# A change to a kernel

A Trainium2 kernel in raw Bass. Each change is traced through the code before it is run; then its result is given, and at the end why.

## The inputs

From the reference program:

~~~python
D_MODEL = 1024
BATCH = 1
SEQ = 1024
DEPTH = 1
HEAD_DIM = 64
N_SB_HEADS = 6
DIL_GROUPS = ((128, 1), (512, 4), (2048, 16))
HG = 2
N_DIL_HEADS = HG * len(DIL_GROUPS)
N_X_HEADS = 4
N_MEM = 256
D_FF = 2816
N_BUCKETS = 32
MAX_DISTANCE = 2048
Q_BLOCK = 128
EPS = 1e-6
N_BRANCH = 3
SB_W = N_SB_HEADS * HEAD_DIM
DIL_W = N_DIL_HEADS * HEAD_DIM
DIL_OUT_W = HG * HEAD_DIM
X_W = N_X_HEADS * HEAD_DIM
IN_COLS = 3 * SB_W + 3 * DIL_W + X_W + N_BRANCH * D_MODEL
kernel_name = "hybrid_gated_stickbreak_dilated_memory_macaron"
_drawn_inputs = setup_inputs
def setup_inputs(seed: int = 0) -> dict:
    key = jax.random.key(seed)
    ks = jax.random.split(key, 24)
    f32 = jnp.float32
    def w(k, shape, fan_in, mult=1.0):
        return jax.random.normal(k, shape, f32) * (mult * fan_in ** -0.5)
    def gain(k, shape):
        return 1.0 + 0.05 * jax.random.normal(k, shape, f32)
    return {
        "x": jax.random.normal(ks[0], (BATCH, SEQ, D_MODEL), f32),
        "mem": jax.random.normal(ks[1], (BATCH, N_MEM, D_MODEL), f32),
        "rel_bias": 0.2 * jax.random.normal(ks[2], (N_BUCKETS, N_DIL_HEADS), f32),
        "ffn1_norm": gain(ks[3], (DEPTH, D_MODEL)),
        "ffn1_w_gu": w(ks[4], (DEPTH, D_MODEL, 2 * D_FF), D_MODEL),
        "ffn1_w_down": w(ks[5], (DEPTH, D_FF, D_MODEL), D_FF),
        "mix_norm": gain(ks[6], (DEPTH, D_MODEL)),
        "mem_norm": gain(ks[7], (DEPTH, D_MODEL)),
        "w_in": w(ks[8], (DEPTH, D_MODEL, IN_COLS), D_MODEL),
        "w_mem_kv": w(ks[9], (DEPTH, D_MODEL, 2 * X_W), D_MODEL),
        "dil_q_gain": gain(ks[10], (DEPTH, HEAD_DIM)),
        "dil_k_gain": gain(ks[11], (DEPTH, HEAD_DIM)),
        "x_q_gain": gain(ks[12], (DEPTH, HEAD_DIM)),
        "x_k_gain": gain(ks[13], (DEPTH, HEAD_DIM)),
        "w_br_sb": w(ks[14], (DEPTH, SB_W, D_MODEL), SB_W),
        "w_br_dil": w(ks[15], (DEPTH, DIL_OUT_W, D_MODEL), DIL_OUT_W),
        "w_br_x": w(ks[16], (DEPTH, X_W, D_MODEL), X_W),
        "w_out": w(ks[17], (DEPTH, D_MODEL, D_MODEL), D_MODEL),
        "ffn2_norm": gain(ks[18], (DEPTH, D_MODEL)),
        "ffn2_w_gu": w(ks[19], (DEPTH, D_MODEL, 2 * D_FF), D_MODEL),
        "ffn2_w_down": w(ks[20], (DEPTH, D_FF, D_MODEL), D_FF),
    }
def setup_inputs(seed=0):
    import zlib
    import numpy as np
    out = dict(_drawn_inputs(seed))
    spreads = {}
    factors = {'rel_bias': 26.037,
     'ffn1_norm': 2.728,
     'mem_norm': 8.0,
     'dil_q_gain': 8.0,
     'dil_k_gain': 8.0,
     'x_q_gain': 8.0,
     'x_k_gain': 8.0,
     'ffn2_norm': 3.089}
    for name, (base, spread) in spreads.items():
        noise = np.random.default_rng([zlib.crc32(name.encode()), seed]).standard_normal(out[name].shape)
        drawn = base * np.exp(spread * noise) if base else spread * noise
        out[name] = jnp.asarray(drawn.astype(out[name].dtype))
    for name, factor in factors.items():
        out[name] = (out[name] * factor).astype(out[name].dtype)
    return out
~~~

## The kernel

This version passes the check below. Parts that the changes do not touch are left out, as marked.

~~~python
from contextlib import ExitStack
import numpy as np
import concourse.bass as bass
from concourse import mybir
P = 128
D = 1024
S = 1024
DT = D // P
FF = 2816
FT = FF // P
MEM = 256
MB = MEM // P
# ... lines 13 to 33 left out
BR_OF = ((0, 3), (3, 4), (4, 6))
BR_TURN = (0, 2, 1)
MERGE = [(0, b) for b in range(3)] + [(1, b) for b in range(3)]
MERGE += [(m, 3 + b) for m in range(2) for b in BR_TURN]
MERGE += [(m, b) for m in range(2, DT) for b in (0, 1, 2, 3, 5, 4)]
FILL = 4
HI_AT = (0, 1, 2, 5, 3, 4)
def merge_count(m, b):
    return MERGE.index((m, b)) + 1
def merge_pair(m, b):
    c = MERGE.index((m, b))
    return 2 if c < FILL else c % 4 if c < FILL + 2 else (0, 1, 3, 2)[(c + 2) % 4]
def merge_free(m, b):
    c, pair = MERGE.index((m, b)), merge_pair(m, b)
    return max((i + 1 for i in range(c) if merge_pair(*MERGE[i]) == pair), default=0)
def merge_unit(m, b):
    if b < 3:
        return U_MERGE + 3 * m + b if m < 2 else U_MERGE + 4 * m + b
    return U_MERGE + 6 + m if m < 2 else U_MERGE + 4 * m + 3
DIL = ((128, 1), (512, 4), (2048, 16))
RES, NAT = 3 * P, 2 * P
DN = 32
TOE = 1408
TOE_KINDS = ((2, 0, 8, 256, 0), (1, 0, 8, 256, 256), (1, -4, 8, 256, 512), (1, 4, 8, 256, 768), (0, 128, 1, 384, 1024))
BIAS_AT = ((0, 0, P), (1, P, P), (2, 2 * P, P), (0, 3 * P, P), (3, 4 * P, P), (1, 5 * P, P), (4, 6 * P, 2 * P))
BIAS_W = 8 * P
F32 = mybir.dt.float32
F32R = mybir.dt.float32r
ALU = mybir.AluOpType
ACT = mybir.ActivationFunctionType
AX = mybir.AxisListType
PROJ = [("norm", MEM), ("norm", MEM), ("turn", MEM), ("turn", MEM)]
PROJ += [("copy", S), ("copy", S), ("turn", S)]
PROJ += [("norm", S)] * 6 + [("turn", S)] * 2
PR_SB, PR_DIL = 4, 7
def count_before(kinds, n):
    return sum(k in kinds for k, _ in PROJ[:n])
def kept_before(n):
    return count_before(("norm",), n) - count_before(("norm",), PR_DIL)
def aux_before(n):
    return count_before(("norm", "turn"), n)
def proj_unit(n):
    return U_MEM[n] if n < PR_SB else U_SB + n - PR_SB if n < PR_DIL else U_DIL + 1 + n - PR_DIL
def proj_pair(n):
    return 2 if n < PR_SB else n - PR_SB if n < PR_SB + 2 else 3 if n < PR_DIL else 2 + (n - PR_DIL) % 2
def proj_from(n):
    return 512 * (n % 2) if n < PR_SB else 0
def aux_pair(n):
    return proj_pair(n) if n >= PR_DIL else 3 if n < PR_SB else 2
PAIR_STEPS, SB_STEPS = 12, 36
def sb_step(s):
    p, i = divmod(s, PAIR_STEPS)
    c, j = (1, 7 - i) if i < 8 else (0, 11 - i)
    return p, c, j, max(j * P - 512 * c, 0)
def on_edge(s):
    return sb_step(s)[2] >= 4 * sb_step(s)[1]
def edges_before(s):
    return sum(on_edge(i) for i in range(s))
def chain_first(s):
    return s % PAIR_STEPS in (0, 8)
def chain_last(s):
    return s % PAIR_STEPS in (7, 11)
def chains_before(s):
    return sum(chain_last(i) for i in range(s))
BESIDE = 9
# ... lines 99 to 108 stand in the diff
    return (s - 28) // 2 if s >= 28 and s % 2 == 0 else None
def is_qk(half):
    return half is not None and half < 12 and half // 2 % 3 < 2
def halves_before(half, kind):
    return sum(kind(i) for i in range(half))
def layer(nc, x, mem, weights, gains, head_gains, rel_bias, consts, onehot, out):
    ctx = ExitStack()
    with ctx:
        base = -(-nc.sbuf_base // 64) * 64
        def at(name, off, shape, dt=F32):
            return nc.alloc_sbuf_tensor_at(name, shape, dt, offset=base + off)
        def sem(name):
            return ctx.enter_context(nc.semaphore(name))
        K = 1024
        XT = 0
        HH, HL = 32 * K, 64 * K
        RAW = 96 * K
        WH, WL = RAW + 4 * K * NRAW, RAW + 4 * K * (NRAW + NW)
        MISC = WL + 4 * K * NW
        AR = MISC + 7936
        xT = at("xT", XT, [P, DT, S])
        h_hi = at("h_hi", HH, [P, DT, S], F32R)
        h_lo = at("h_lo", HL, [P, DT, S], F32R)
        raw = at("raw", RAW, [P, NRAW, 1024])
        w_hi = at("w_hi", WH, [P, NW, 8, P], F32R)
        w_lo = at("w_lo", WL, [P, NW, 8, P], F32R)
        cst = at("cst", MISC, [P, 7, P])
        ident, _, _, ones, head_ones, sb_open, sb_shut = (cst[:, i, :] for i in range(7))
        mkT = at("mkT", MISC + 3584, [P, 2, MEM])
        mv = at("mv", MISC + 3584 + 2048, [P, MB, MEM])
        sm = MISC + 3584 + 4096
        g32 = at("g32", sm, [P, 4, DT])
        small = at("small", sm + 128, [P, 22])
        hg, m_ss, m_rs, x_low, x_den, x_rden = (small[:, i:i + w] for i, w in ((0, 4), (4, MB), (6, MB), (8, 4), (12, 4), (16, 4)))
        eps_d, eps_h = (small[:, i:i + 1] for i in range(20, 22))
        x_nat = at("x_nat", HH, [P, DT, 8, P])
        g_raw = at("g_raw", AR, [P, 4, DT])
        hg_raw = at("hg_raw", AR + 128, [P, 4])
        m_nat = at("m_nat", AR + 8 * K, [P, MB, D])
        m_sq = at("m_sq", AR + 44 * K, [P, D])
        mT = at("mT", AR + 24 * K, [P, DT, MEM])
        oh = at("oh", AR + 56 * K, [33, TOE])
        mT_hi = at("mT_hi", AR + 48 * K, [P, DT, MEM], F32R)
        mT_lo = at("mT_lo", AR + 24 * K, [P, DT, MEM], F32R)
        rel = at("rel", sm + 224, [33, 6])
        toe = at("toe", AR + 62 * K, [2, TOE])
        a_hi = at("a_hi", AR, [P, 2 * GT, S], F32R)
        a_lo = at("a_lo", AR + 16 * K, [P, 2 * GT, S], F32R)
        silu = at("silu", AR + 32 * K, [P, 2, S])
        glu = at("glu", AR + 40 * K, [P, 2, S])
        sq = at("sq", AR + 56 * K, [P, 2, S])
        acc = at("acc", AR + 64 * K, [P, S])
        rB = at("rB", AR + 68 * K, [P, S])
        pr_mem = [at(f"pr_mem{i}", AR + (4 + i) * K, [P, MEM]) for i in range(3)]
        pr_x = [at(f"pr_x{i}", AR + (56 + 4 * i) * K, [P, S]) for i in range(3)]
        sq_full, sq_lo = at("sq_full", XT + 28 * K, [P, S]), at("sq_lo", XT + 28 * K, [P, S], F32R)
        sq_hi = at("sq_hi", AR + 12 * K, [P, S], F32R)
        ones_r, head_r = at("ones_r", MISC + 3 * 512, [P, P], F32R), at("head_r", MISC + 4 * 512, [P, P], F32R)
        acc_hi = [None, at("acc_hi1", AR + 48 * K, [P, S], F32R), at("acc_hi2", AR, [P, S], F32R)]
        acc_lo = at("acc_lo", AR + 64 * K, [P, S], F32R)
        xq_sq_hi = at("xq_sq_hi", AR + 36 * K, [P, 2, 512], F32R)
        xq_kept_last = at("xq_kept_last", AR + 38 * K, [P, 512])
        xq_sq, xq_sq_lo = at("xq_sq", AR + 8 * K, [P, 2, 512]), at("xq_sq_lo", AR + 8 * K, [P, 2, 512], F32R)
# ... lines 172 to 249 left out
        xq_square, xq_sums, xq_kept, xq_ln, xq_rstd, xq_newton, xq_final = (
# ... lines 251 to 269 left out
        def at_turn(k, i, step=BODY):
            return k if i is None else step * i + k
# ... lines 272 to 293 left out
        def sb_weights_of(s):
            if s == SB_STEPS - 1:
# ... lines 296 to 366 left out
        def _(pool):
# ... lines 368 to 391 left out
            for s in range(SB_STEPS):
                if on_edge(s):
                    sb_mask(s)
                if xq_at(s) is not None:
                    xq_square_split(xq_at(s))
# ... lines 397 to 425 left out
        def _(act):
            def split_hi(k, i=None):
                if i is None and k >= UNITS:
# ... lines 429 to 566 left out
            ffn(0, U_LOOP1 - 2 * GT)
            act.preload_act_table_set("natural_log_exp_and_others")
            act.wait_ge(toe_out, 16)
            for hh in range(2):
                act.dma_start(toe_keep[hh], toe_row[hh:hh + 1, :].to_broadcast([P, TOE])).then_inc(toe_spread, 16)
            for k in range(DT):
                act.wait_ge(down_added, DT * (NGRP - 1) + k + 1)
                gain_hi(k, 1)
                square(1, k)
            split_hi(U_SB - 1 + AHEAD)
            sums_hi(1)
            act.wait_ge(h_ready, 16)
            act.wait_ge(sq_done, 16)
            act.dma_start(x_keep[:, :], xT[:, :, :].rearrange("p k s -> p (k s)")).then_inc(x_kept, 16)
            rstd(1)
            def d_evacuate(n):
                w = d_width(n)
                act.wait_ge(d_turned, n + 1)
                after(act, d_pv, n - 2)
                nc.scalar.activation(d_pT[:, n % 3, 0:w], bank(2 + n % 2)[:, 0:w], ACT.Copy).then_inc(d_pT_ready, 1)
            def sb_explog(s):
                l, z = sb_l[:, s % 2, :, sb_step(s)[3]:], sb_scores_of(s)[:, :, sb_step(s)[3]:]
                act.wait_ge(sb_z, s + 1)
                after(act, sb_lo, s - 1)
                nc.scalar.activation(l, z, ACT.Abs).then_inc(sb_abs, 1)
                act.wait_ge(sb_abs, s + 1)
                nc.scalar.activation(l, l, ACT.Exp, scale=-1.0).then_inc(sb_exp, 1)
                after(act, sb_av, s - 3)
                nc.scalar.activation(sb_weights_of(s)[:, :, sb_step(s)[3]:], z, ACT.Copy).then_inc(sb_kept, 1)
                act.wait_ge(sb_exp, s + 1)
                if on_edge(s):
                    act.wait_ge(sb_exp_masked, edges_before(s) + 1)
                nc.scalar.activation(l, l, ACT.Ln, bias=1.0).then_inc(sb_ln, 1)
            def sb_weights(s):
                a = sb_weights_of(s)[:, :, sb_step(s)[3]:]
                act.wait_ge(sb_added, s + 1)
                nc.scalar.activation(a, a, ACT.Exp).then_inc(sb_a_ready, 1)
            def qk_hi(half):
                b, cols = half_of(half)
                act.wait_ge(bs_copied, half + 1)
                nc.scalar.activation(qk_tile(half, 0), pr_x[b % 3][:, cols], ACT.Copy).then_inc(qk_hi_done, 1)
            def xq_squares(q):
                b, cols = half_of(12 + q)
                act.wait_ge(bs_copied, 12 + q + 1)
                after(act, xq_sums, q - 1)
                nc.scalar.activation(xq_sq[:, (q + 1) % 2, :], x_q[:, b - 6, cols], ACT.Square).then_inc(xq_square, 1)
                nc.scalar.activation(xq_sq_hi[:, (q + 1) % 2, :], x_q[:, b - 6, cols], ACT.Square).then_inc(xq_square_hi, 1)
            def xq_factor(q):
                cols = half_of(q)[1]
                act.wait_ge(xq_kept, q + 1)
                after(act, xq_final, q - 1)
                nc.scalar.activation(pr_x[1][:, cols], xq_sums_kept(q), ACT.Ln, bias=eps_h[:, 0:1]).then_inc(xq_ln, 1)
                act.wait_ge(xq_ln, q + 1)
                nc.scalar.activation(pr_x[1][:, cols], pr_x[1][:, cols], ACT.Exp, scale=-0.5).then_inc(xq_rstd, 1)
                act.wait_ge(xq_rstd, 2 * q + 1)
                nc.scalar.activation(pr_x[0][:, cols], pr_x[1][:, cols], ACT.Square).then_inc(xq_rstd, 1)
            projections(PR_SB, PR_DIL)
            act.wait_ge(x_kept, 16)
            sb_explog(0)
            sb_explog(1)
            for s in range(SB_STEPS):
                if s:
# ... lines 629 to 636 stand in the diff
                    xq_squares(xq_at(s + 2))
                if xq_at(s) in (0, 1, 2):
                    xq_factor(xq_at(s))
            sb_weights(SB_STEPS - 1)
            def x_exp(n):
                act.wait_ge(xa_low, n + 1)
                after(act, xa_turned, 2 * n)
                for b in range(4):
                    nc.scalar.activation(x_p[:, b, :], ps[:, 0, b * MEM:(b + 1) * MEM], ACT.Exp, bias=x_low[:, b:b + 1], scale=-1.0,
                                         accum_out=x_den[:, b:b + 1]).then_inc(xa_exp, 1)
            x_exp(0)
            for n in range(9):
                p = PR_DIL + n
                if n == 1:
                    act.wait_ge(xq_final, 4)
                if n == 0:
                    split_hi(proj_unit(p) + AHEAD)
                    xq_factor(3)
                if n < 8:
                    for b in range(MB):
                        act.wait_ge(xa_turned, 2 * n + b + 1)
                        after(act, xa_pv, n)
                        nc.scalar.activation(x_pT[:, b, :], ps[:, 1, 512 * b:512 * b + 512], ACT.Copy).then_inc(xa_pT, 1)
                if n:
                    proj_square(p - 1)
                if 0 < n < 8:
                    split_hi(proj_unit(p) + AHEAD)
                if n + 1 < 8:
                    x_exp(n + 1)
                if n:
                    proj_keep(p - 1)
                if n:
                    proj_rstd(p - 1)
            for n in range(DN):
                w = d_width(n)
                act.wait_ge(d_biased, n + 1)
                nc.scalar.activation(d_p[:, n % 3, 0:w], d_p[:, n % 3, 0:w], ACT.Exp, bias=d_stat(0, n), scale=-1.0,
                                     accum_out=d_stat(1, n)).then_inc(d_exp, 1)
                if n:
                    d_evacuate(n - 1)
                if n % 8 == 0:
                    split_hi(U_MERGE + n // 8 + AHEAD)
            d_evacuate(DN - 1)
            def o_hi(i):
                nc.scalar.activation(oM_hi[:, HI_AT[i], :], o_tile(i), ACT.Copy).then_inc(o_hi_done, 1)
            def gate_sigmoid(m, b):
                act.wait_ge(mg_taken, merge_count(m, b))
                nc.scalar.activation(gate_tile(m, b), gate_tile(m, b), ACT.Sigmoid).then_inc(gate_done, 1)
            split_hi(merge_unit(1, 1) + AHEAD)
            act.wait_ge(d_gaps, 2)
            nc.scalar.activation(d_w[:].rearrange("p g h c -> p (g h c)"), d_w[:].rearrange("p g h c -> p (g h c)"),
                                 ACT.Exp).then_inc(d_weighed, 1)
            act.wait_ge(d_pv, DN)
            for i in (0, 1, 2, 4, 5):
                o_hi(i)
            split_hi(merge_unit(1, 2) + AHEAD)
            for b in range(3):
                gate_sigmoid(0, b)
            for b in range(2):
                gate_sigmoid(1, b)
            act.wait_ge(d_o, 1)
            o_hi(3)
# ... lines 699 to 738 left out
        def _(dve):
            def split_lo(k, i=None):
                if i is None and k >= UNITS:
# ... lines 742 to 958 left out
            def sb_softplus(s):
                a = sb_step(s)[3]
                l, hi, lo = sb_l[:, s % 2, :, a:], sp_hi[:, s % 2, :, a:], sp_lo[:, s % 2, :, a:]
                dve.wait_ge(sb_kept, s + 1)
                dve.wait_ge(sb_ln, s + 1)
                if on_edge(s):
                    dve.wait_ge(sb_z_masked, edges_before(s) + 1)
                nc.vector.scalar_tensor_tensor(out=l, in0=sb_weights_of(s)[:, :, a:], scalar=0.0, in1=l,
                                               op0=ALU.max, op1=ALU.add).then_inc(sb_soft, 1)
                dve.wait_ge(sb_soft, s + 1)
                if s >= 2 and chain_last(s - 2):
                    dve.wait_ge(sb_tri, s - 1)
                elif s >= 2:
                    dve.wait_ge(sb_rest, rests_before(s - 1))
                nc.vector.tensor_copy(hi, l).then_inc(sb_hi, 1)
                dve.wait_ge(sb_hi, s + 1)
                nc.vector.tensor_tensor(lo, l, hi.bitcast(F32), ALU.subtract).then_inc(sb_lo, 1)
            def sb_add(s):
                a = sb_step(s)[3]
                dve.wait_ge(sb_tri, s + 1)
                w = sb_weights_of(s)[:, :, a:]
                nc.vector.tensor_tensor(w, w,
                                        ps[:, 2, :].rearrange("p (h c) -> p h c", h=2)[:, :, a:], ALU.add).then_inc(sb_added, 1)
            def sb_out(s):
                p, c, j, a = sb_step(s)
                dve.wait_ge(sb_av, s + 1)
                nc.vector.tensor_copy(o_sb[:, p, 512 * c:512 * c + 512], sb_out_bank).then_inc(sb_o, 1)
            def beside_copy(half):
                b, cols = half_of(half)
                if half % 2:
                    dve.wait_ge(unit_done, beside_unit(b) + 1)
                else:
                    dve.wait_ge(bs_done, b + 1)
                to = x_q[:, b - 6, cols] if b in (6, 7) else pr_x[b % 3][:, cols]
                if b < 6 and b % 3 == 0:
                    nc.vector.scalar_tensor_tensor(out=to, in0=beside_bank, scalar=HD ** -0.5, in1=rB[:, cols],
                                                   op0=ALU.mult, op1=ALU.mult).then_inc(bs_copied, 1)
                else:
                    nc.vector.tensor_tensor(to, beside_bank, rB[:, cols], ALU.mult).then_inc(bs_copied, 1)
            def qk_lo(half):
                b, cols = half_of(half)
                dve.wait_ge(qk_hi_done, 2 + halves_before(half + 1, is_qk))
                nc.vector.tensor_tensor(qk_tile(half, 1), pr_x[b % 3][:, cols], qk_tile(half, 0).bitcast(F32),
                                        ALU.subtract).then_inc(qk_done, 1)
            def v_out(half):
                b, cols = half_of(half)
                c = half % 2
                dve.wait_ge(bs_turned, halves_before(half + 1, is_v))
                to = sb_v[(1 + b // 3) % 2] if b < 6 else v_dil(0)
                nc.vector.tensor_copy(to[:, 4 * c:4 * c + 4, :],
                                      beside_bank.rearrange("p (b c) -> p b c", c=P)).then_inc(bs_v, 1)
            def xq_keep(q):
                dve.wait_ge(xq_sums, q + 1)
                if q == 2:
                    dve.wait_ge(xq_newton, 1)
                nc.vector.tensor_copy(xq_sums_kept(q), xq_bank(q)).then_inc(xq_kept, 1)
            def xq_scale(q):
                t, cols = half_of(q)
                sq, rs = pr_x[0][:, cols], pr_x[1][:, cols]
                dve.wait_ge(xq_rstd, 2 * q + 2)
                nc.vector.scalar_tensor_tensor(out=sq, in0=xq_sums_kept(q), scalar=HD * EPS, in1=sq,
                                               op0=ALU.add, op1=ALU.mult).then_inc(xq_newton, 1)
                nc.vector.scalar_tensor_tensor(out=x_q[:, t, cols], in0=x_q[:, t, cols], scalar=hg[:, 2:3], in1=rs,
                                               op0=ALU.mult, op1=ALU.mult).then_inc(xq_newton, 1)
                dve.wait_ge(xq_newton, 3 * q + 2)
                nc.vector.tensor_scalar(sq, sq, -0.5, 1.5, ALU.mult, ALU.add).then_inc(xq_newton, 1)
                dve.wait_ge(xq_newton, 3 * q + 3)
                nc.vector.tensor_tensor(x_q[:, t, cols], x_q[:, t, cols], sq, ALU.mult).then_inc(xq_final, 1)
            nc.vector.tensor_copy(tri[:], cst[:, 1:3, :]).then_inc(tri_ready, 1)
            projections(PR_SB, PR_DIL)
            dve.wait_ge(x_kept, 16)
            sb_softplus(0)
# ... lines 1031 to 1053 stand in the diff
            xq_scale(1)
            sb_out(SB_STEPS - 1)
            for n in range(9):
                p = PR_DIL + n
                behind = n > 1 and PROJ[p - 2][0] == "norm"
                if behind and PROJ[p - 1][0] == "turn":
                    proj_final(p - 2)
                if n:
                    proj_copy(p - 1)
                if behind and PROJ[p - 1][0] == "norm":
                    proj_final(p - 2)
                if n < 8:
                    split_lo(proj_unit(p) + AHEAD)
                if n == 0:
                    xq_scale(2)
                if n + 1 < 8:
                    x_lowest(n + 1)
                if n < 8:
                    pair, quarter = divmod(n, 4)
                    dve.wait_ge(xa_pv, n + 1)
                    nc.vector.tensor_copy(o_x[:, pair, 256 * quarter:256 * quarter + 256], bank(2)[:, 0:256]).then_inc(xa_o, 1)
                if n == 0:
                    xq_scale(3)
                if n + 1 < 8:
                    x_divide(n + 1)
                if 0 < n < 8 and PROJ[p - 1][0] == "turn":
                    proj_final(p - 1)
            def gate_scale(m, b):
                dve.wait_ge(unit_done, merge_unit(m, b) + 1)
                if m > 1:
                    dve.wait_ge(gated_sum, 2 * m)
                nc.vector.tensor_tensor(gate_tile(m, b), ps[:, merge_pair(m, b), :], rB[:], ALU.mult).then_inc(mg_taken, 1)
            def d_take(q):
                src, to = d_group(q)
                dve.wait_ge(d_pv, 8 * q + 8)
                nc.vector.tensor_copy(to, src).then_inc(d_taken, 1)
            for n in range(DN):
                w = d_width(n)
                if n == 0:
                    dve.wait_ge(bias_in[0], 16 * len(BIAS_AT))
                    dve.wait_ge(bias_in[1], 16 * len(BIAS_AT))
                dve.wait_ge(d_z, n + 1)
                after(dve, d_turned, n - 2)
                nc.vector.tensor_tensor_reduce(d_p[:, n % 3, 0:w], ps[:, 0, n % 2 * 512:n % 2 * 512 + w], d_bias(n), 1.0, 3e38,
                                               ALU.add, ALU.min, d_stat(0, n)).then_inc(d_biased, 1)
                if n == 1:
                    proj_final(len(PROJ) - 1)
                if n % 8 == 1:
                    if n > 8:
                        gate_scale(0, n // 8 - 1)
                    split_lo(U_MERGE + n // 8 + AHEAD)
                if n >= 10 and n % 8 == 2:
                    d_take((n - 10) // 8)
            def d_weigh():
                low12, low0 = d_st[:, 0, 0], d_st0[:, 0]
                den12, den0 = d_st[:, 1, 0], d_st0[:, 1]
                dve.wait_ge(d_st_in, 16)
                dve.wait_ge(d_biased, DN)
                nc.vector.tensor_tensor(d_low[:], low12, low0, ALU.min).then_inc(d_lowest, 1)
                dve.wait_ge(d_lowest, 1)
                nc.vector.tensor_tensor(d_w[:, 0], d_low[:], low12, ALU.subtract).then_inc(d_gaps, 1)
                nc.vector.tensor_tensor(d_w[:, 1], d_low[:], low0, ALU.subtract).then_inc(d_gaps, 1)
                dve.wait_ge(d_weighed, 1)
# ... lines 1117 to 1200 left out
        def _(pe):
            def mm(o, a, b, start, stop):
                return pe.matmul(o, a, b, start=start, stop=stop, skip_group_check=True)
            def product(pair, slot, hi, lo, width, tiles=DT, w0=0, there=None, k0=0, k1=None, read=None, to=0):
                halves = [(c, min(c + 512, width)) for c in range(0, width, 512)]
                for k in range(k0, tiles if k1 is None else k1):
# ... lines 1207 to 1214 left out
                    if read is not None and k < tiles - 1:
# ... lines 1216 to 1246 left out
            def gate_or_up_part(part, k, t, k0, k1):
                if k0 == 0:
                    pe.wait_ge(hi_done, k + 1)
                    after(pe, (gate_scaled, up_scaled)[part], t)
                for j in range(k0, k1):
                    high_high(part, k % NW, j)
                    high_rest(part, k % NW, j)
                if k0 == 0:
                    pe.wait_ge(split_done, k + 1)
                for j in range(k0, k1):
                    last = rest_high(part, k % NW, j, j == DT - 1)
                if k1 == DT:
# ... lines 1259 to 1268 left out
            def down(g, k, slot, i=None, finish=None):
# ... lines 1270 to 1277 left out
                pe.wait_ge(split_done, at_turn(k, i) + (GT if i is not None else 1))
# ... lines 1279 to 1281 left out
                if i is None:
# ... lines 1283 to 1290 left out
                for m in range(0 if i is not None else 2, DT):
                    pair = 2 + m % 2
                    if m >= 2 or i is None:
# ... lines 1294 to 1345 left out
            def proj(n, hi, lo, there=None, k0=0, k1=DT):
                kind, w = PROJ[n]
                if k0 == 0:
# ... lines 1349 to 1362 left out
                last = product(proj_pair(n), proj_unit(n) % NW, hi, lo, w, there=there, k0=k0, k1=k1, to=proj_from(n))
                if k1 == DT:
# ... lines 1365 to 1445 left out
                     there=(lambda k: pe.wait_ge(mT_split, k + 1)) if n == 0 else None)
            pe.wait_ge(ones_ready, 2)
            norm_sum(0)
            memory(0)
            memory(1)
            pe.wait_ge(newton, 1)
            proj_aux(0)
            memory(2)
            gate_or_up_part(0, U_FIRST[1][0], 1, 0, 4)
            proj_aux(1)
            gate_or_up_part(0, U_FIRST[1][0], 1, 4, DT)
            proj_aux(2)
            memory(3)
            gate_or_up_part(1, U_FIRST[1][1], 1, 0, 3)
            proj_aux(3)
            gate_or_up_part(1, U_FIRST[1][1], 1, 3, DT)
            pe.wait_ge(onehot_in, 16)
            pe.wait_ge(consts_ready, 4)
            pe.wait_ge(pr_final, PR_SB)
            for g, _, _, w, c in TOE_KINDS:
                last = mm(ps[0:2, 2 + c // 1024, c % 1024:c % 1024 + w], rel[:, 2 * g:2 * g + 2], oh[:, c:c + w], True, True)
            last.then_inc(toe_done, 1)
            ffn(0, U_LOOP1 - 2 * GT, 0)
            def sb_scores(s):
                p, c, j, a = sb_step(s)
                after(pe, sb_kept, s - 1)
                if s % PAIR_STEPS == 0:
                    pe.wait_ge(qk_done, 2 + 4 * p)
                for i, (k, q) in enumerate(((2, 0), (2, 1), (3, 0))):
                    for h in range(2):
                        r = h * HD
                        last = mm(ps[:, s % 2, 512 * h + a:512 * h + 512], sb_qk[r:r + HD, p % 2, k, j * P:(j + 1) * P],
                                  sb_qk[r:r + HD, p % 2, q, 512 * c + a:512 * c + 512], i == 0, i == 2)
                last.then_inc(sb_z, 1)
            def sb_within(s):
                a = sb_step(s)[3]
                if chain_first(s):
                    after(pe, sb_added, s)
                pe.wait_ge(sb_hi, s + 1)
                for h in range(2):
                    mm(carry(h)[:, a:], tri[:, 0, :], sp_hi[:, s % 2, h, a:], chain_first(s), False)
                pe.wait_ge(sb_lo, s + 1)
                for h in range(2):
                    last = mm(carry(h)[:, a:], tri[:, 0, :], sp_lo[:, s % 2, h, a:], False, True)
                last.then_inc(sb_tri, 1)
            def sb_carry(s):
                a = sb_step(s)[3]
                if chain_last(s):
                    return
                pe.wait_ge(sb_added, s + 1)
                for part in (sp_hi, sp_lo):
                    for h in range(2):
                        last = mm(carry(h)[:, a:], tri[:, 1, :], part[:, s % 2, h, a:], False, True)
                last.then_inc(sb_rest, 1)
            def sb_values(s):
                p, c, j, a = sb_step(s)
                if chain_first(s):
                    after(pe, sb_o, chains_before(s))
                if s % PAIR_STEPS == 0 and p:
                    pe.wait_ge(bs_v, 2 * p)
                pe.wait_ge(sb_a_ready, s + 1)
                for h in range(2):
# ... lines 1508 to 1526 stand in the diff
                if k == DT - 1:
                    last.then_inc(unit_done if half % 2 else bs_done, 1)
            def v_turn(half):
                c = half % 2
                pe.wait_ge(bs_copied, half + 1)
                for b in range(4):
                    last = pe.transpose(beside_bank[:, b * P:(b + 1) * P], pr_x[2][:, 512 * c + b * P:512 * c + (b + 1) * P], ident)
                last.then_inc(bs_turned, 1)
            def xq_sum(q):
                pe.wait_ge(xq_square, q + 1)
                if q < 3:
                    pe.wait_ge(bs_copied, 14 + q)
                else:
                    pe.wait_ge(sb_kept, SB_STEPS - 1)
                pe.wait_ge(xq_split, q + 1)
                mm(xq_bank(q), head_r[:], xq_sq_hi[:, (q + 1) % 2, :], True, False)
                mm(xq_bank(q), head_r[:], xq_sq_lo[:, (q + 1) % 2, :], False, True).then_inc(xq_sums, 1)
            proj(PR_SB, hh, hl)
            proj(PR_SB + 1, hh, hl, k1=1)
            norm_sum(1)
            proj(PR_SB + 1, hh, hl, k0=1)
            proj(PR_SB + 2, hh, hl)
            def x_scores(n):
                pair, quarter = divmod(n, 4)
                after(pe, xa_exp, 4 * n)
                if n % 2 == 0:
                    pe.wait_ge(xq_final, n // 2 + 1)
                for b in (0, 2, 1, 3):
                    r, q0 = b // 2 * HD, (2 * quarter + b % 2) * P
                    last = mm(ps[:, 0, b * MEM:(b + 1) * MEM], x_q[r:r + HD, pair, q0:q0 + P], mkT[r:r + HD, pair, :], True, True)
                last.then_inc(xa_z, 1)
            pe.wait_ge(tri_ready, 1)
            pe.wait_ge(pr_copied, PR_SB + 2)
            sb_scores(0)
            sb_scores(1)
# ... lines 1562 to 1592 stand in the diff
            def x_turn(n):
                pe.wait_ge(xa_prob, n + 1)
                after(pe, xa_pT, 2 * n)
                after(pe, xa_o, n)
                for mb in range(MB):
                    for b in range(4):
                        last = pe.transpose(ps[:, 1, mb * 512 + b * P:mb * 512 + (b + 1) * P], x_p[:, b, mb * P:(mb + 1) * P], ident)
                    last.then_inc(xa_turned, 1)
            def x_values(n):
                for mb in range(MB):
                    pe.wait_ge(xa_pT, 2 * n + mb + 1)
                    for head in range(2):
                        r, c = head * HD, n // 4 * P + head * HD
                        last = mm(bank(2)[r:r + HD, 0:256], mv[:, mb, c:c + HD], x_pT[:, mb, 256 * head:256 * head + 256],
                                  mb == 0, mb == MB - 1)
                last.then_inc(xa_pv, 1)
            def d_scores(n):
                _, i, residue = d_block(n)
                own, other = slice(i * P, (i + 1) * P), slice(i // 2 * 2 * P, (i // 2 * 2 + 2) * P)
                after(pe, d_biased, n)
                for head in range(2):
                    r = head * HD
                    if residue:
                        mm(bank(head)[:, 0:P], d_qk[r:r + HD, 2, own], d_qk[r:r + HD, 5, own], True, True)
                    else:
                        mm(bank(head)[:, 0:d_width(n)], d_qk[r:r + HD, 0, own],
                           d_qk[r:r + HD, 3, max(i - 1, 0) * P:(i + 1) * P], True, True).then_inc(d_z, 1)
                if residue:
                    for head in range(2):
                        r = head * HD
                        mm(bank(head)[:, P:RES], d_qk[r:r + HD, 1, own], d_qk[r:r + HD, 4, other], True, True).then_inc(d_z, 1)
            pe.wait_ge(sb_added, SB_STEPS)
            for n in range(8):
                if n == 1:
                    pe.wait_ge(sb_o, 6)
                    pe.wait_ge(bs_v, 6)
                proj(PR_DIL + n, hh, hl, k1=1)
                if n:
                    x_turn(n)
                proj(PR_DIL + n, hh, hl, k0=1, k1=DT // 2)
                if n == 0:
                    sb_values(SB_STEPS - 2)
                    sb_values(SB_STEPS - 1)
                if n == 0:
                    x_turn(n)
                if n < 7:
                    x_scores(n + 1)
                if n:
                    x_values(n)
                proj(PR_DIL + n, hh, hl, k0=DT // 2, k1=DT - 2)
                if n:
                    proj_aux(PR_DIL + n - 1)
                if n == 0:
                    x_values(n)
                proj(PR_DIL + n, hh, hl, k0=DT - 2)
            pe.wait_ge(xa_exp, 32)
            pe.wait_ge(pr_final, aux_before(PR_DIL + 6))
            d_scores(0)
            def d_turn(n):
                pe.wait_ge(d_exp, n + 1)
                after(pe, d_pT_ready, n - 1)
                for i in range(d_width(n) // P):
                    last = pe.transpose(bank(2 + n % 2)[:, i * P:(i + 1) * P], d_p[:, n % 3, i * P:(i + 1) * P], ident)
                last.then_inc(d_turned, 1)
            def d_values(n):
# ... lines 1658 to 1661 left out
                held = ((2, i), (1, i // 2 * 2), (1, i // 2 * 2 + 1)) if residue else [(0, kb) for kb in range(max(i - 1, 0), i + 1)]
                for j, (g, kb) in enumerate(held):
                    for head in range(2):
                        r = head * HD
                        last = mm(ps[r:r + HD, 3, i * P:(i + 1) * P], v_dil(g)[:, kb, r:r + HD],
                                  d_pT[:, (n + head) % 3, j * P:(j + 1) * P], j == 0, j == len(held) - 1)
                        if j == len(held) - 1:
                            last.then_inc(d_pv, 1)
            def gate_part(m, b, k0=0, k1=DT):
                u = merge_unit(m, b)
                if k0 == 0:
                    pe.wait_ge(split_done, u + 1)
                    after(pe, mg_taken, merge_free(m, b))
                last = product(merge_pair(m, b), u % NW, hh, hl, S, k0=k0, k1=k1)
                if k1 == DT:
# ... lines 1677 to 1695 left out
            def branches(m):
                u = merge_unit(m, 3)
                pe.wait_ge(split_done, u + 1)
                for b in BR_TURN:
# ... lines 1700 to 1704 left out
                    k0, k1 = BR_OF[b]
                    product(merge_pair(m, 3 + b), u % NW, lambda k: oM_hi[:, HI_AT[k0 + k], :], lambda k: oM_lo[:, k0 + k, :], S,
                            tiles=k1 - k0, w0=k0).then_inc(br_done if b != BR_TURN[2] else unit_done, 1)
# ... lines 1708 to 1809 left out
~~~

## The check

Each version is built for the chip and then run in the instruction-level simulator with its race detector on. The run must end, and the outputs must be finite and agree with the reference within bounds. A version can fail by a data race, a semaphore race, a deadlock, NaN or inf, wrong values, a read of memory that it has not written, or a refusal by the build. The simulator fills memory that was never written with NaN and refuses most reads of bytes that still belong to an earlier tile.

## Change 1, to the kernel above

~~~diff
--- before.py
+++ after.py
@@ -99,10 +99,8 @@
 assert 4 * BESIDE == SB_STEPS
 def beside_unit(b):
     return U_SB + 3 + b
-def beside_half(s):
-    return s // 2
 def half_done(s):
-    return s // 2 if s % 2 and s >= 0 else None
+    return s // 2 - 1 if s % 2 == 0 and s else None
 def is_v(half):
     return half is not None and half // 2 % 3 == 2
 def xq_at(s):
@@ -629,8 +627,8 @@
                     sb_weights(s - 1)
                 if s + 2 < SB_STEPS:
                     sb_explog(s + 2)
-                if is_qk(half_done(s - 1)):
-                    qk_hi(half_done(s - 1))
+                if is_qk(half_done(s)):
+                    qk_hi(half_done(s))
                 if s % 4 == 1:
                     split_hi(beside_unit(s // 4) + AHEAD)
                 if xq_at(s + 2) is not None and s + 2 < SB_STEPS:
@@ -1031,23 +1029,24 @@
             for s in range(SB_STEPS):
                 if s:
                     sb_add(s - 1)
-                if is_v(half_done(s - 1)):
-                    v_out(half_done(s - 1))
+                if half_done(s) is not None:
+                    beside_copy(half_done(s))
+                if s + 1 < SB_STEPS:
+                    sb_softplus(s + 1)
+                if xq_at(s) is not None:
+                    xq_keep(xq_at(s))
+                if is_v(half_done(s)):
+                    v_out(half_done(s))
                 if xq_at(s - 4) == 0:
                     xq_scale(0)
-                if xq_at(s) is not None:
-                    xq_keep(xq_at(s))
-                if s + 1 < SB_STEPS:
-                    sb_softplus(s + 1)
                 if s % 4 == 2:
                     split_lo(beside_unit(s // 4) + AHEAD)
-                if is_qk(half_done(s - 1)):
-                    qk_lo(half_done(s - 1))
+                if is_qk(half_done(s)):
+                    qk_lo(half_done(s))
                 if s and chain_last(s - 1):
                     sb_out(s - 1)
-                if half_done(s) is not None:
-                    beside_copy(half_done(s))
             sb_add(SB_STEPS - 1)
+            beside_copy(2 * BESIDE - 1)
             x_lowest(0)
             v_out(2 * BESIDE - 1)
             x_divide(0)
@@ -1508,19 +1507,18 @@
                     r = h * HD
                     last = mm(sb_out_bank[r:r + HD, a:], sb_v[p % 2][:, j, r:r + HD], sb_weights_of(s)[:, h, a:], chain_first(s), j == 0)
                 last.then_inc(sb_av, 1)
-            def beside(s, i, j):
-                half = beside_half(s)
+            def beside(half, k0, k1):
                 b, cols = half_of(half)
-                u, k0 = beside_unit(b), 4 * (s % 2) + i
+                u = beside_unit(b)
                 if k0 == 0:
                     if half % 2 == 0:
                         pe.wait_ge(split_done, u + 1)
                     after(pe, bs_copied, half)
                     if half and is_v(half - 1):
                         pe.wait_ge(bs_v, halves_before(half, is_v))
-                    if xq_at(s) is not None:
-                        pe.wait_ge(xq_kept, xq_at(s) + 1)
-                for k in range(k0, k0 + j - i):
+                    if xq_at(2 * half) is not None:
+                        pe.wait_ge(xq_kept, xq_at(2 * half) + 1)
+                for k in range(k0, k1):
                     mm(beside_bank, w_hi[:, u % NW, k, :], hh(k)[:, cols], k == 0, False)
                     mm(beside_bank, w_hi[:, u % NW, k, :], hl(k)[:, cols], False, False)
                     last = mm(beside_bank, w_lo[:, u % NW, k, :], hh(k)[:, cols], False, k == DT - 1)
@@ -1562,31 +1560,30 @@
             proj_aux(PR_SB + 2)
             beside(0, 0, 3)
             for s in range(SB_STEPS):
-                odd = s % 2
+                odd, half = s % 2, s // 2
                 if odd:
-                    beside(s, -1, 2)
+                    k0, k1 = (3, 5) if s == 1 else (1, 4)
+                    beside(half, k0, k1)
                     sb_carry(s - 1)
-                    beside(s, 2, 4)
-                held = is_v(half_done(s - 1)) or xq_at(s) is not None
-                if s and not odd and not held:
-                    beside(s, 0, 2)
+                    beside(half, k1, 6)
+                if s and not odd:
+                    beside(half - 1, 6, 8)
                     sb_carry(s - 1)
                 if not odd and s + 2 < SB_STEPS:
                     sb_scores(s + 2)
                     sb_scores(s + 3)
-                if is_v(half_done(s - 1)):
-                    v_turn(half_done(s - 1))
+                if is_v(half_done(s)):
+                    v_turn(half_done(s))
                 if xq_at(s) is not None:
                     xq_sum(xq_at(s))
-                if held:
-                    sb_carry(s - 1)
                 if s and not odd:
                     sb_values(s - 2)
                     sb_values(s - 1)
-                    beside(s, 0 if held else 2, 3)
+                    beside(half, 0, 1)
                 if s == 0:
                     pe.wait_ge(pr_final, aux_before(PR_DIL))
                 sb_within(s)
+            beside(2 * BESIDE - 1, 6, 8)
             pe.wait_ge(xq_kept, 4)
             x_scores(0)
             v_turn(2 * BESIDE - 1)
~~~

### Trace

**Step 1. The hunks, in order.**
- Helpers: `beside_half` is removed. `half_done(s)` becomes `s // 2 - 1` on even s > 0 (it was `s // 2` on odd s).
- ACT loop: `qk_hi` is keyed on `half_done(s)` instead of `half_done(s - 1)`. It touches `bs_copied`, `qk_hi_done` and `pr_x`.
- DVE loop: `beside_copy` moves from the step's end to just after `sb_add`. `sb_softplus(s + 1)` follows, then `xq_keep`, `v_out`, `xq_scale(0)`, `split_lo`, `qk_lo`, `sb_out`. `beside_copy(17)` is added after the loop. It touches `bs_copied`, `bs_v`, `xq_kept`, `xq_newton` and the sb semaphores.
- PE `beside`: the arguments become (half, k0, k1). The `xq_kept` wait is keyed on `xq_at(2 * half)`.
- PE loop: the k ranges are cut anew, `held` is removed, and `sb_carry(s - 1)` on even steps always comes before the scores. `beside(17, 6, 8)` follows the loop.

**Step 2. Are the k ranges of each half complete?**
- Half 0: `beside(0, 0, 3)` before the loop. At s=1, (3, 5) and then (5, 6). At s=2, `beside(0, 6, 8)`. That is k = 0..7 once each.
- Half 1: (0, 1) at s=2, (1, 4) and (4, 6) at s=3, (6, 8) at s=4.
- Half 17: (0, 1) at s=34, (1, 4) and (4, 6) at s=35, (6, 8) after the loop.

Each half has one start at k=0 and one stop at k=7, and the increment under `if k == DT - 1` fires once per half. The ranges are complete.

**Step 3. Is the bank of `beside` reused too early?** At even s, PE finishes half s/2-1, runs `v_turn` if that half is a v half, and then starts half s/2 with `after(pe, bs_copied, half)` and, after a v half, the wait on `bs_v`. For s=12, half 6 follows half 5. `halves_before(6, is_v)` counts halves 4 and 5, so the wait is `bs_v` >= 2, reached by `v_out(5)` in DVE step 12. Those waits, with the `xq_kept` wait where `xq_at(2 * half)` is not None, precede the half's first matmul into the bank, so the old contents have been read.

**Step 4. Can the DVE copy at the head of a step block?** At s=2, `sb_add(1)` needs `sb_tri` >= 2, which is `sb_within(1)` in PE step 1. `beside_copy(0)` then needs `bs_done` from `beside(0, 6, 8)`, the first PE work of step 2, which waits on nothing. `sb_softplus(3)` needs `sb_kept` and `sb_ln` >= 4, from `sb_explog(3)` in ACT step 1, and `sb_rest` from `sb_carry(1)`. That carry needs `sb_added` >= 2, just given. The chain moves.

**Step 5. Can `v_out` behind `sb_softplus` stall PE?** At s=10, half 4 is a v half. PE does `beside(4, 6, 8)`, `sb_carry(9)`, the scores, `v_turn(4)`, the values, then waits on `bs_v` at `beside(5, 0, 1)`. DVE reaches `v_out(4)` after `sb_softplus(11)`, whose waits are `sb_explog(11)` in ACT step 9 and `sb_carry(9)`, issued before PE's wait. With the old `held` branch the carry came after `v_turn`; now it comes first, so no circle arises here.

**Step 6. Are the qk operands ready?** Half 3 is copied in DVE step 8. `qk_hi(3)` and `qk_lo(3)` are in the same step on ACT and DVE. ACT reaches `qk_hi` after `sb_weights(7)` and `sb_explog(10)`, fed by PE step 8. `sb_scores(12)`, issued in PE step 10, waits `qk_done` >= 6. That count is reached by `qk_lo(3)`.

**Step 7. The q-norm part, steps 26 to 34.** `xq_at` gives 0, 1, 2, 3 at s = 28, 30, 32, 34. `xq_squares(0)` in ACT step 26 waits `bs_copied` >= 13, which is `beside_copy(12)` in DVE step 26. `xq_squares(2)` in ACT step 30 waits for 15, which is half 14 in DVE step 30, and for `xq_sums` >= 1 from PE step 28. `xq_sum(2)` in PE step 32 waits `bs_copied` >= 16, half 15 in DVE step 32. The producers for PE's sums are in place. The splits themselves run on Pool in lines left out.

**Step 8. The moved `xq_keep` against `xq_scale(0)`.** The lines are:

`if q == 2:` / `dve.wait_ge(xq_newton, 1)`

in `xq_keep`, and in the loop `if xq_at(s - 4) == 0: xq_scale(0)`. Which step runs each?
- `xq_at(s - 4) == 0` requires s - 4 = 28, so s = 32.
- `xq_at(s) == 2` requires s = 32.

Both fall in the same DVE step. In the old text `xq_scale(0)` stood above `xq_keep`. In the new text the order is `xq_keep(xq_at(s))`, `v_out`, then `xq_scale(0)`.

**Step 9. Does anything else raise `xq_newton` before then?** The printed increments are the three `.then_inc(xq_newton, 1)` in `xq_scale`, all on DVE. The waits `3 * q + 2` and `3 * q + 3` in that function give 2 and 3 for q=0, which is exactly its own two and three increments, so the count leaves no room for another producer. `xq_scale(0)` is called in the loop only at s=32; `xq_scale(1)` is after the loop, and 2 and 3 are later still. At DVE step 32 the value is therefore 0.

DVE takes its queue in order: the Trainium skill's PSUM page states that the VectorE queue is strict FIFO. A wait in the DVE program for `xq_newton` >= 1 thus stands before the only instructions that can raise it. No other engine can release it.

**Step 10. What stops as a result?** DVE stops in `xq_keep(2)` after `beside_copy(15)` and `sb_softplus(33)`. PE in step 32 reaches `beside(16, 0, 1)`, which needs `xq_kept` >= 3 and never gets it. ACT's `xq_factor(2)` needs the same count. The run cannot end, on any schedule.

**Step 11. The loop's end.** `beside_copy(17)` after `sb_add(35)` waits `unit_done` from `beside(17, 6, 8)`, and `v_turn(17)` waits `bs_copied` >= 18. These pair up, but they are never reached.

**Step 12. Weighing.** The ranges, the bank handover and the sb chain hold on the printed waits, and no earlier race came up. The fault in steps 8 and 9 is certain and independent of timing: a self-wait on DVE in step 32. The forecast is that the version will hang, with DVE waiting on `xq_newton` for an increment placed later in its own queue.

Verdict before the run: it deadlocks (chance of passing: 2 in 100).

### Result

The version deadlocked.

~~~text
DeadlockException: Deadlock detected!
simulate(): machine quiescent with 20 timeline(s) still parked — deadlock:
  core 0 I-10395: parked on SemWait { wait: SyncWait { sync_type: semaphore, id: 124, ant_name: Some("split_done"), wait_mode: sem_ge_reg, wait_value: None, wait_reg: Some("SP_tmp_163") }, receive_overhead_ns: 0 }
  core 0 I-1187: parked on SemWait { wait: SyncWait { sync_type: semaphore, id: 199, ant_name: Some("xq_kept"), wait_mode: sem_ge_imm, wait_value: Some(3), wait_reg: None }, receive_overhead_ns: 4 }
  core 0 I-2821: parked on SemWait { wait: SyncWait { sync_type: semaphore, id: 202, ant_name: Some("xq_newton"), wait_mode: sem_ge_imm, wait_value: Some(1), wait_reg: None }, receive_overhead_ns: 7 }
  core 0 I-352: parked on SemWait { wait: SyncWait { sync_type: semaphore, id: 176, ant_name: Some("sb_exp"), wait_mode: sem_ge_imm, wait_value: Some(36), wait_reg: None }, receive_overhead_ns: 35 }
[cut]
~~~

## Trying a fix

Step 9 found this fault. In the printed part of the cut message, I-2821 is parked on `xq_newton` >= 1, which is `xq_keep(2)` ahead of `xq_scale(0)` in DVE step 32; I-1187 is parked on `xq_kept` >= 3, which that copy should raise.

~~~diff
--- before.py
+++ after.py
@@ -1034,10 +1034,10 @@
                 if s + 1 < SB_STEPS:
                     sb_softplus(s + 1)
+                if xq_at(s - 4) == 0:
+                    xq_scale(0)
                 if xq_at(s) is not None:
                     xq_keep(xq_at(s))
                 if is_v(half_done(s)):
                     v_out(half_done(s))
-                if xq_at(s - 4) == 0:
-                    xq_scale(0)
                 if s % 4 == 2:
                     split_lo(beside_unit(s // 4) + AHEAD)
~~~

`xq_scale(0)` now raises `xq_newton` to 3 before `xq_keep(2)` waits for 1. Its own outside wait, `xq_rstd` >= 2, is met by `xq_factor(0)` in ACT step 28, which needs only `xq_kept` >= 1, so no new circle forms. The moved softplus, copies and carries keep their order. The remaining risk is a race that the deadlock hid in steps 32 to 35 or after the loop, where banks and Pool lines are left out. Chance of passing: 86 in 100.

The patched version passed the check.

The run confirms that the version ends within bounds with no race reported; it was not run on a chip. The patch cures the fault: `xq_newton` is raised before `xq_keep(2)` waits for it. The change's moves stay, except that this copy is again behind `xq_scale(0)`. In the forecast, "which needs only `xq_kept` >= 1" is false: `xq_factor(0)` also waits for `xq_ln` >= 1 and `xq_rstd` >= 1, both raised by its own activations.

## Why change 1 failed

The rule that decides the case is in the code: an in-order queue cannot meet a wait whose only increments stand later in it. In the kernel before the change, `xq_scale(0)` stood directly above `xq_keep`, which protected these lines.

A chip would hang too: the Trainium skill's PSUM page calls the VectorE queue strict FIFO, and its hang page lists unsatisfiable semaphore waits as a cause.

The trace in hindsight. The forecast was right, and by the real cause. Steps 8 and 9 decided it, and they hold. Step 5's list of waits is incomplete: `on_edge(11)` holds, so `sb_softplus(11)` also waits on `sb_z_masked`, whose producer is not printed. Step 4 leaves out the same wait for `sb_softplus(3)`.

Step 7 left the splits to Pool lines not printed; since DVE is parked beyond the `xq_sums` wait of `xq_keep(2)`, the third sum was delivered. Step 11's tail was not reached in the failing version. The patched version ran to its end, which agrees with its pairing of waits and with the range and bank counts of steps 2 and 3. The trace named no second fault, and no run showed one.

To carry over. When calls inside one engine's unrolled loop are reordered, list each semaphore that the engine both waits on and raises itself, and evaluate the guards with numbers to find the trip on which each call fires. Where a wait cannot reach its count without the engine's own increments, those increments must stand before it in the queue, on the same trip or on an earlier one.
